# A change to a kernel

A Trainium2 kernel in Tile. Each change is traced through the code before it is run; then its result is given, and at the end why.

## The inputs

From the reference program:

~~~python
D_MODEL = 1024
BATCH = 1
SEQ = 512
DEPTH = 2
D_MIX = D_MODEL
MLA_HEADS = 8
QK_NOPE_DIM = 64
QK_ROPE_DIM = 32
V_HEAD_DIM = 64
Q_LORA_RANK = 256
KV_LORA_RANK = 128
MLA_WIDTH = MLA_HEADS * V_HEAD_DIM
ROPE_THETA = 10000.0
Q_BLOCK = 128
SSM_WIDTH = D_MIX - MLA_WIDTH
SSM_GROUP = 16
SSM_GROUPS = SSM_WIDTH // SSM_GROUP
SSM_STATE = 64
DT_MIN = 0.001
DT_MAX = 0.1
IN_WIDTH = Q_LORA_RANK + KV_LORA_RANK + QK_ROPE_DIM + SSM_WIDTH
MEM_LEN = 256
X_HEADS = 4
X_HEAD_DIM = D_MODEL // X_HEADS
D_FF = -(-8 * D_MODEL // (3 * 256)) * 256
EPS = 1e-6
kernel_name = 'hybrid_mla_s5_memory_decoder'
~~~

The reference program's inputs, by name, type and shape:

~~~text
x: float32 [1, 512, 1024]
mem: float32 [1, 256, 1024]
positions: int32 [1, 512]
norm_mix_g: float32 [2, 1024]
w_in: float32 [2, 1024, 928]
q_norm_g: float32 [2, 256]
w_uq: float32 [2, 256, 768]
kv_norm_g: float32 [2, 128]
w_ukv: float32 [2, 128, 1024]
ssm_lambda_re: float32 [2, 32, 64]
ssm_lambda_im: float32 [2, 32, 64]
ssm_log_dt: float32 [2, 32]
ssm_b_re: float32 [2, 32, 64, 16]
ssm_b_im: float32 [2, 32, 64, 16]
ssm_c_re: float32 [2, 32, 16, 64]
ssm_c_im: float32 [2, 32, 16, 64]
ssm_d: float32 [2, 512]
ssm_w_glu: float32 [2, 512, 512]
ssm_b_glu: float32 [2, 512]
attn_out_g: float32 [2, 512]
ssm_out_g: float32 [2, 512]
w_out: float32 [2, 1024, 1024]
norm_x_g: float32 [2, 1024]
mem_norm_g: float32 [2, 1024]
w_xq: float32 [2, 1024, 1024]
w_xkv: float32 [2, 1024, 2048]
w_xo: float32 [2, 1024, 1024]
norm_ffn_g: float32 [2, 1024]
w_gate: float32 [2, 1024, 2816]
w_up: float32 [2, 1024, 2816]
w_down: float32 [2, 2816, 1024]
final_norm_g: float32 [1024]
~~~

## The kernel

This version passes the check below. Parts that the changes do not touch are left out, as marked.

~~~python
import math
from contextlib import ExitStack
import numpy as np
import concourse.bass as bass
import concourse.tile as tile
from concourse import mybir
from concourse._compat import with_exitstack
F32 = mybir.dt.float32
F32R = mybir.dt.float32r
I32 = mybir.dt.int32
AF = mybir.ActivationFunctionType
ALU = mybir.AluOpType
PSUM = bass.MemoryType.PSUM
DRAM = bass.MemoryType.DRAM
DM, S, L, MEM = 1024, 512, 2, 256
H, NOPE, ROPE, VD = 8, 64, 32, 64
QR, KVR = 256, 128
G, GC, ST = 32, 16, 64
DFF = 2816
NFF = DFF // 128
XH, XD = 4, 256
EPS = 1e-6
THETA = 10000.0
T = 8
NJ = S // T
KT = DM // 128
COLS = {}
# ... lines 28 to 31 left out
    _c += _w
NCOL = _c
CID, CMASK, CE, CE16, CROPE = 0, 128, 256, 384, 400
NCONST = 416
MAGIC = 12582912.0
TWO_PI = 2.0 * math.pi
PI_A = 6.28125
PI_B = float(np.float32(np.floor((TWO_PI - PI_A) * 2.0 ** 21) / 2.0 ** 21))
PI_C = TWO_PI - PI_A - PI_B
PI_LIM = 3.1415925
FF_CHUNKS = ((0, 8), (8, 7), (15, 7))
# ... lines 43 to 46 left out
def lay_out(v):
# ... lines 48 to 51 left out
    out["pos"] = np.tile(v["positions"].reshape(1, S), (128, 1))
    const = np.zeros((128, NCONST), np.float32)
# ... lines 54 to 56 left out
    const[:64, CE:CE + 128] = (r[:64, None] % 32 == r[None, :] % 32)
    const[:, CE16:CE16 + 16] = (r[:, None] % 16 == r[None, :16])
    freqs = np.float32(THETA) ** (-np.arange(0, ROPE, 2, dtype=np.float32) / np.float32(ROPE))
    for base, c in ((0, CROPE), (64, CROPE + 4)):
        for i in range(64):
            p = base + i
            const[p, c] = freqs[i % 16]
            const[p, c + 1] = -1.0 if i < 32 else 0.0
            const[p, c + 2] = 0.0 if i < 32 else (-1.0 if i % 32 < 16 else 1.0)
            const[p, c + 3] = math.pi / 2 if i < 32 else 0.0
    out["const"] = const
    def col(a):
        return a.reshape(L, -1, 128).transpose(0, 2, 1)
# ... lines 70 to 73 left out
    def state(a):
        return a.reshape(L, G // 2, 2 * ST).transpose(0, 2, 1)
    ldt = np.broadcast_to(v["ssm_log_dt"][:, :, None], (L, G, ST))
    def mat(a):
        return a.reshape(L, G // 2, 2 * ST, GC).transpose(0, 2, 1, 3).reshape(L, 128, (G // 2) * GC)
# ... lines 79 to 115 left out
class Trunk:
    def __init__(self, ctx, tc, A, out, depth=L, dbg=None):
        self.tc, self.nc, self.A, self.out, self.dbg = tc, tc.nc, A, out, dbg or {}
        self.sb = ctx.enter_context(tc.tile_pool(name="sb", bufs=1))
        self.ps = ctx.enter_context(tc.tile_pool(name="ps", bufs=1, space=PSUM))
        self.dr = ctx.enter_context(tc.tile_pool(name="dr", bufs=1, space=DRAM))
        self.depth = depth
        self.n = 0
    BUFS = {"raw": 2, "whi": 2, "wlo": 2, "hi": 20, "lo": 20, "tmp": 6, "R": 4, "s5b": 6, "s5w": 3, "P": 2,
            "mm": 4, "s": 2, "t": 2, "sm": 8, "stat": 4, "sc": 3}
    def t(self, shape, tag, dtype=F32, name=None):
        self.n += 1
        return self.sb.tile(list(shape), dtype, tag=tag, name=name or f"{tag}{self.n}", bufs=self.BUFS.get(tag, 1))
    def p(self, tag):
        self.n += 1
        return self.ps.tile([128, 512], F32, tag=tag, name=f"{tag}{self.n}", bufs=self.BUFS[tag])
    def dram(self, shape, name):
        return self.dr.tile(list(shape), F32, tag=name, name=name)
    def load_w(self, ap):
        nc, width = self.nc, ap.shape[-1]
        raw = self.t([128, 1024], "raw")
        hi = self.t([128, 1024], "whi", F32R)
        lo = self.t([128, 1024], "wlo", F32R)
        raw, hi, lo = raw[:, :width], hi[:, :width], lo[:, :width]
# ... lines 140 to 143 left out
    def mm3(self, ps, pairs):
        n = len(pairs)
        for i, ((wh, wl), (xh, xl)) in enumerate(pairs):
            self.nc.tensor.matmul(ps, wh, xh, start=i == 0, stop=False)
            self.nc.tensor.matmul(ps, wh, xl, start=False, stop=False)
            last = self.nc.tensor.matmul(ps, wl, xh, start=False, stop=i == n - 1)
        return last
    def after(self, ins, dep):
        if dep is not None:
            self.tc.add_manual_dep(ins.ins, dep.ins.name,
# ... lines 154 to 156 left out
    def slot(self):
        return self.t([128, 512], "hi", F32R), self.t([128, 512], "lo", F32R)
    def split(self, src, scale=None, out=None, lo_eng=None, dep=None):
        nc = self.nc
        eng = lo_eng or nc.vector
        hi, lo = out or self.slot()
        if scale is None:
            a = nc.scalar.activation(hi, src, AF.Copy)
            b = eng.tensor_tensor(lo, src, hi.bitcast(F32), ALU.subtract)
        else:
            a = nc.scalar.activation(hi, src, AF.Copy, scale=scale)
            b = eng.scalar_tensor_tensor(lo, src, scale, hi.bitcast(F32), ALU.mult, ALU.subtract)
        self.after(a, dep)
        self.after(b, dep)
        return hi, lo
    def load_w_slots(self, ap):
        raw = self.t([128, 1024], "raw")
        width = ap.shape[-1]
        self.nc.sync.dma_start(raw[:, :width], ap)
        return [self.split(raw[:, c:c + 512]) for c in range(0, width, 512)]
    def stats(self, tiles, dim, bcast=True, add_eng=None):
        nc = self.nc
        n = tiles[0].shape[-1]
        nb = n // 128
        acc = self.t([128, 512], "tmp")[:, :n]
        for i, x in enumerate(tiles):
            if i == 0:
                nc.scalar.activation(acc, x, AF.Square)
            else:
                sq = self.t([128, 512], "tmp")[:, :n]
                nc.scalar.activation(sq, x, AF.Square)
                (add_eng or nc.gpsimd).tensor_tensor(acc, acc, sq, ALU.add)
        ps = self.p("t")
        for b in range(nb):
            nc.tensor.matmul(ps[:, b:b + 1], acc[:, b * 128:(b + 1) * 128], self.ones[:, 0:1], start=True, stop=True)
        ms = self.t([128, 4], "stat")[:, :nb]
        nc.vector.tensor_scalar(ms, ps[:, :nb], 1.0 / dim, EPS, ALU.mult, ALU.add)
        col = self.t([128, 4], "stat")[:, :nb]
        nc.gpsimd.tensor_tensor(col, ms, self.mhalf[:, :nb], ALU.pow)
        if not bcast:
            return col, None
        dg = self.t([128, 4, 128], "tmp")[:, :nb]
        nc.vector.tensor_tensor(dg, self.ident.unsqueeze(1).to_broadcast([128, nb, 128]),
                                col.unsqueeze(2).to_broadcast([128, nb, 128]), ALU.mult)
        ps2 = self.p("t")[:, :n]
        nc.tensor.matmul(ps2, self.ones, dg.rearrange("p a b -> p (a b)"), start=True, stop=True)
        R = self.t([128, 512], "R")[:, :n]
        nc.scalar.activation(R, ps2, AF.Copy)
        return col, R
    def setup(self):
        nc, A = self.nc, self.A
# ... lines 208 to 225 left out
        nc.scalar.activation(self.maskr, c[:, CMASK:CMASK + 128], AF.Copy)
    def rope_tables(self):
        nc, c = self.nc, self.c
        pos = self.t([128, 512], "tmp", I32)
        nc.sync.dma_start(pos, self.A["pos"])
        posf = self.t([128, 512], "tmp")
        nc.vector.tensor_copy(posf, pos)
        self.base = []
        for par, c0, r0 in ((0, CROPE + 4, 64), (1, CROPE, 0)):
            b = self.t([128, 512], f"base{par}")
            rr = slice(r0, r0 + 64)
            nc.vector.memset(b[64 - r0:128 - r0], 1.0)
            ang = self.t([128, 512], "tmp")
            nc.vector.tensor_scalar(ang[rr], posf[rr], c[rr, c0:c0 + 1], None, ALU.mult)
            red = self.reduce(ang[rr], self.t([128, 512], "tmp")[rr], self.t([128, 512], "tmp")[rr])
            ab = self.t([128, 512], "tmp")[rr]
            nc.vector.scalar_tensor_tensor(ab, red, -1.0, red, ALU.mult, ALU.max)
            nc.vector.tensor_scalar(ab, ab, c[rr, c0 + 1:c0 + 2], c[rr, c0 + 3:c0 + 4], ALU.mult, ALU.add)
            nc.vector.scalar_tensor_tensor(ab, red, c[rr, c0 + 2:c0 + 3], ab, ALU.mult, ALU.add)
            nc.scalar.activation(b[rr], ab, AF.Sin)
            self.base.append(b)
    def load_h(self, src, split=False):
        self.hs = []
        for b in range(2):
            ht = self.t([128, 4, S], "s5b")
            if split:
                for k in range(4):
                    self.nc.sync.dma_start(ht[:, k], src[4 * b + k])
            else:
                self.nc.sync.dma_start(ht, src[4 * b:4 * b + 4].rearrange("k p t -> p k t"))
            self.hs += [ht[:, k] for k in range(4)]
    def reduce(self, ang, k, r):
        nc = self.nc
        nc.vector.tensor_scalar(k, ang, 1.0 / TWO_PI, MAGIC, ALU.mult, ALU.add)
        nc.vector.tensor_scalar(k, k, MAGIC, None, ALU.subtract)
        nc.vector.scalar_tensor_tensor(r, k, -PI_A, ang, ALU.mult, ALU.add)
        nc.vector.scalar_tensor_tensor(r, k, -PI_B, r, ALU.mult, ALU.add)
        nc.vector.scalar_tensor_tensor(r, k, -PI_C, r, ALU.mult, ALU.add)
        nc.vector.tensor_scalar(r, r, PI_LIM, -PI_LIM, ALU.min, ALU.max)
        return r
    def mem_stats(self):
        nc = self.nc
        acc = self.t([128, 512], "tmp")[:, :MEM]
        for k in range(KT):
            if k % 2 == 0:
                mem = self.t([128, 2, MEM], "tmp")
                nc.sync.dma_start(mem, self.A["memT"][k:k + 2].rearrange("k p m -> p k m"))
            if k == 0:
                nc.scalar.activation(acc, mem[:, 0, :], AF.Square)
            else:
                sq = self.t([128, 512], "tmp")[:, :MEM]
                nc.scalar.activation(sq, mem[:, k % 2, :], AF.Square)
                nc.gpsimd.tensor_tensor(acc, acc, sq, ALU.add)
        ps = self.p("t")
        for b in range(2):
            nc.tensor.matmul(ps[:, b:b + 1], acc[:, b * 128:(b + 1) * 128], self.ones[:, 0:1], start=True, stop=True)
        ms = self.t([128, 4], "stat")[:, :2]
        nc.vector.tensor_scalar(ms, ps[:, :2], 1.0 / DM, EPS, ALU.mult, ALU.add)
        self.mcol = self.t([128, 2], "mcol")
        nc.gpsimd.tensor_tensor(self.mcol, ms, self.mhalf[:, :2], ALU.pow)
        dg = self.t([128, 4, 128], "tmp")[:, :2]
        nc.vector.tensor_tensor(dg, self.ident.unsqueeze(1).to_broadcast([128, 2, 128]),
                                self.mcol.unsqueeze(2).to_broadcast([128, 2, 128]), ALU.mult)
        ps2 = self.p("t")[:, :MEM]
        nc.tensor.matmul(ps2, self.ones, dg.rearrange("p a b -> p (a b)"), start=True, stop=True)
        self.mR = self.t([128, MEM], "mR")
        nc.scalar.activation(self.mR, ps2, AF.Copy)
    def s5_params(self, l):
        nc, V, P = self.nc, self.nc.vector, self.nc.gpsimd
        slot = self.t([128, 2048], "s5b")
# ... lines 296 to 305 left out
        Bre, Bim, Cre, Cim = (pk[:, 48 + i * 256:48 + (i + 1) * 256].rearrange("p (q c) -> p q c", c=16)
                              for i in range(4))
# ... lines 308 to 312 left out
        k, r, ab, sn, cs = sl(), sl(), sl(), sl(), sl()
# ... lines 314 to 319 left out
        Q = slot2[:, :960].rearrange("p (q w) -> p q w", q=4)
        pw = slot2[:, 960:1536].rearrange("p (x t q) -> p x t q", x=4, t=9)
        Pre, Pim, Are, Aim = pw[:, 0], pw[:, 1], pw[:, 2], pw[:, 3]
        t1, t2 = sl(4), sl(4)
# ... lines 324 to 360 left out
        Bbr, Bbi = bb[:, 0], bb[:, 1]
        def f(x):
            return x.unsqueeze(2).to_broadcast([128, 16, 16])
        w = self.t([128, 16, 16], "tmp")
        V.tensor_tensor(Bbr, f(fr), Bre, ALU.mult)
        V.tensor_tensor(w, f(fi), Bim, ALU.mult)
        V.tensor_tensor(Bbr, Bbr, w, ALU.subtract)
        w = self.t([128, 16, 16], "tmp")
        V.tensor_tensor(Bbi, f(fr), Bim, ALU.mult)
        V.tensor_tensor(w, f(fi), Bre, ALU.mult)
        V.tensor_tensor(Bbi, Bbi, w, ALU.add)
        nCim = Cim
        V.tensor_scalar(nCim, Cim, -1.0, None, ALU.mult)
        bd = self.t([128, 2, 16, 2, 16], "s5b")
# ... lines 375 to 377 left out
            P.tensor_copy(bd[rr, :, :, g2, :], bb[rr])
        dBT, dCA, dQ = self.dram([2, 4, 128, 512], f"dBT{l}"), self.dram([2, 4, 128, 512], f"dCA{l}"), \
            self.dram([512, 240], f"dQ{l}")
        psK = self.p("t")
        n = 0
        for q in range(4):
            qs = slice(4 * q, 4 * q + 4)
            def pb(x, lo, m):
                return x[:, lo:lo + m, qs].rearrange("p t q -> p q t").unsqueeze(3).to_broadcast([128, 4, m, 16])
            def cb(x, m):
                return x[:, qs, :].unsqueeze(2).to_broadcast([128, 4, m, 16])
            for ri in range(2):
                E = V if ri == 0 else P
                bt = self.t([128, 4, 8, 16], "tmp")
                tt = self.t([128, 4, 8, 16], "tmp")
                x, y, op = (Bbr, Bbi, ALU.subtract) if ri == 0 else (Bbi, Bbr, ALU.add)
                self.bmul(E, bt, Pre, 0, 8, x, qs)
                self.bmul(E, tt, Pim, 0, 8, y, qs)
                E.tensor_tensor(bt, bt, tt, op)
                pt = self.p("t")
                for i in range(4):
                    nc.tensor.transpose(pt[:, i * 128:(i + 1) * 128], bt[:, i].rearrange("p a b -> p (a b)"),
                                        self.ident)
                bs = self.t([128, 512], "s5w")
                nc.scalar.activation(bs, pt, AF.Copy)
                nc.sync.dma_start(dBT[ri, q], bs)
            cas = []
            for ri in range(2):
                E = V if ri == 0 else P
                ca = self.t([128, 4, 9, 16], "tmp")
                tt = self.t([128, 4, 9, 16], "tmp")
                x, y, op = (Cre, nCim, ALU.add) if ri == 0 else (nCim, Cre, ALU.subtract)
                self.bmul(E, ca, Pre, 0, 9, x, qs)
                self.bmul(E, tt, Pim, 0, 9, y, qs)
                E.tensor_tensor(ca, ca, tt, op)
                nc.sync.dma_start(dCA[ri, q].rearrange("p (q c) -> p q c", q=4),
                                  ca.rearrange("p q t c -> p q (t c)")[:, :, 16:144])
                cas.append(ca)
            for i in range(4):
                for ri in range(2):
                    nc.tensor.matmul(psK[32 * i:32 * i + 32, q * 128:(q + 1) * 128],
                                     bd[:, ri, 4 * q + i].rearrange("p a b -> p (a b)"),
                                     cas[ri][:, i, 0:8].rearrange("p t c -> p (t c)"),
                                     start=ri == 0, stop=ri == 1)
        P.memset(Q[:, :, 0:112], 0.0)
        nc.scalar.activation(Q[:, :, 112:240], psK.rearrange("p (q c) -> p q c", q=4), AF.Copy)
        e16 = self.c[:, CE16:CE16 + 16]
# ... lines 425 to 427 left out
        sa = self.t([128, 2, 9, 16], "s5A")
        V.tensor_copy(sa, pw[:, 2:4])
        self.s5 = (dBT, dCA, dQ, sa)
    def bmul(self, E, out, pw, lo, m, x, qs):
        E.tensor_tensor(out, pw[:, lo:lo + m, qs].rearrange("p t q -> p q t").unsqueeze(3).to_broadcast([128, 4, m, 16]),
                        x[:, qs, :].unsqueeze(2).to_broadcast([128, 4, m, 16]), ALU.mult)
    def g(self, l, name, k):
        o, w = COLS[name]
        return self.gn[:, l, o + k:o + k + 1]
    def normed(self, l, name):
        hs = self.hs
        _, R = self.stats(hs, DM)
        return [self.split(hs[k], self.g(l, name, k)) for k in range(KT)], R
    def mm_block(self, ap, X, ps, m=128):
        hi, lo = self.load_w(ap)
        self.mm3(ps, [((hi[:, k * m:(k + 1) * m], lo[:, k * m:(k + 1) * m]), X[k]) for k in range(len(X))])
    def in_proj(self, l):
        nc, A = self.nc, self.A
        X, R = self.normed(l, "mix")
# ... lines 447 to 460 left out
    def in_proj2(self, l, X, R):
        nc, A = self.nc, self.A
        ps = self.p("mm")
        self.mm_block(A["w_ckv"][l, 0], X, ps)
        ckv = self.t([128, 512], "tmp")
        nc.vector.tensor_tensor(ckv, ps, R, ALU.mult)
        self.kvcol, self.kvR = self.stats([ckv], KVR)
        self.ckv = self.split(ckv, self.g(l, "kv", 0))
        ps = self.p("mm")[:64]
        self.mm_block(A["w_kr"][l, 0], X, ps, 64)
        kr = self.t([128, 512], "tmp")[:64]
        nc.vector.tensor_tensor(kr, ps, R[:64], ALU.mult)
        nc.vector.tensor_tensor(kr, kr, self.base[1][:64], ALU.mult)
        ps = self.p("t")
        nc.tensor.matmul(ps, self.c[:64, CE:CE + 128], kr, start=True, stop=True)
        self.krot = self.t([128, 512], "tmp")
        nc.scalar.activation(self.krot, ps, AF.Copy)
        cqs = []
        self.cq = []
        for m in range(2):
            ps = self.p("mm")
            self.mm_block(A["w_cq"][l, m], X, ps)
            cq = self.t([128, 512], "tmp")
            nc.vector.tensor_tensor(cq, ps, R, ALU.mult)
            cqs.append(cq)
            self.cq.append(self.split(cq, self.g(l, "q", m)))
        _, Rq = self.stats(cqs, QR, add_eng=nc.vector)
        self.Rq = []
        for par in range(2):
            r = self.t([128, 512], "R")
            nc.vector.scalar_tensor_tensor(r, Rq, (NOPE + ROPE) ** -0.5, self.base[par], ALU.mult, ALU.mult)
            self.Rq.append(r)
    def mla_prep(self, l):
        nc, A = self.nc, self.A
        krh, krl = self.split(self.krot)
        wk, wv = self.load_w_slots(A["w_ukv"][l])
        vs = []
        for tb in range(4):
            ps = self.p("mm")
            ts = slice(tb * 128, (tb + 1) * 128)
            self.mm3(ps, [((self.ckv[0][:, ts], self.ckv[1][:, ts]), wv)])
            vs.append(self.split(ps, self.kvcol[:, tb:tb + 1]))
        a_all = self.t([128, 4, 512], "s5b")
        a_out = [a_all[:, k] for k in range(4)]
        self.mla_state = (krh, krl, wk, vs, a_out)
        self.done = []
        return a_out
    def mla_pair(self, l, pairs):
        nc, A = self.nc, self.A
        krh, krl, wk, vs, a_out = self.mla_state
        for pair in pairs:
            (wq,) = self.load_w_slots(A["w_uq"][l, pair])
            ps = self.p("mm")
            cs = slice(pair * 128, (pair + 1) * 128)
            self.mm3(ps, [((wk[0][:, cs], wk[1][:, cs]), self.ckv)])
            kf = self.t([128, 512], "tmp")
            nc.vector.tensor_tensor(kf, ps, self.kvR, ALU.mult)
            outs = []
            for par in range(2):
                hd = pair * 2 + par
                dep = self.done[hd - 2] if hd >= 2 else None
                nr = slice(64 * par, 64 * par + 64)
                rr = slice(64 - 64 * par, 128 - 64 * par)
                kh, kl = self.slot()
# ... lines 525 to 544 left out
                for I in range(2):
# ... lines 546 to 554 left out
                    for b in range(I + 1):
# ... lines 556 to 563 left out
                        T_ = self.slot()
# ... lines 565 to 570 left out
                            nc.tensor.matmul(o, vh, ph, start=kb == 0, stop=False)
                            nc.tensor.matmul(o, vh, pl, start=False, stop=False)
                            last = nc.tensor.matmul(o, vl, ph, start=False, stop=kb == i1)
                self.done.append(last)
                outs.append(po)
            a = a_out[pair]
            nc.scalar.activation(a[0:64], outs[0][0:64], AF.Copy)
            nc.vector.tensor_copy(a[64:128], outs[1][64:128])
    def softmax(self, ps):
        nc = self.nc
        n = ps.shape[-1]
        st = self.t([128, 4], "sm")
        nc.vector.tensor_reduce(st[:, 0:1], ps, mybir.AxisListType.X, ALU.max, negate=True)
        p = self.t([128, 512], "P")[:, :n]
        nc.scalar.activation(p, ps, AF.Exp, bias=st[:, 0:1], accum_out=st[:, 1:2])
        nc.vector.reciprocal(st[:, 2:3], st[:, 1:2])
        nc.vector.tensor_scalar(p, p, st[:, 2:3], None, ALU.mult)
        return p
    def s5_scan(self, l):
        nc, V, P = self.nc, self.nc.vector, self.nc.gpsimd
        dBT, dCA, dQ, sa = self.s5
        X = self.t([128, 2, 16, 8, 8], "s5b")
        Xf = X.rearrange("p r q a b -> p r q (a b)")
        for hf in range(2):
            for ri in range(2):
                ps = self.p("s")
                for qq in range(2):
                    q = hf * 2 + qq
                    w = self.t([128, 512], "s5w")
                    nc.sync.dma_start(w, dBT[ri, q])
                    for i in range(4):
                        for g2 in range(2):
                            nc.tensor.matmul(ps[g2 * 64:g2 * 64 + 64, (qq * 4 + i) * 64:(qq * 4 + i + 1) * 64],
                                             w[:, i * 128 + g2 * 64:i * 128 + g2 * 64 + 64],
                                             self.U2[:, (q * 4 + i) * 2 + g2, :], start=True, stop=True)
                nc.scalar.activation(Xf[:, ri, hf * 8:hf * 8 + 8], ps.rearrange("p (q j) -> p q j", j=64), AF.Copy)
        Are, Aim = sa[:, 0], sa[:, 1]
        nAim = self.t([128, 9, 16], "nAim")
        V.tensor_scalar(nAim, Aim, -1.0, None, ALU.mult)
        def step(dst, src, k, nj):
            t1 = self.t([128, 2, 16, 8], "sc")[:, :, :, :nj]
            t2 = self.t([128, 2, 16, 8], "sc")[:, :, :, :nj]
            def c(x):
                return x[:, k].unsqueeze(2).to_broadcast([128, 16, nj])
            for ri in range(2):
                V.tensor_tensor(t1[:, ri], src[:, ri], c(Are), ALU.mult)
            V.tensor_tensor(t2[:, 0], src[:, 1], c(nAim), ALU.mult)
            V.tensor_tensor(t2[:, 1], src[:, 0], c(Aim), ALU.mult)
            V.tensor_tensor(t1, t1, t2, ALU.add)
            V.tensor_tensor(dst, dst, t1, ALU.add)
        for i in range(1, 8):
            step(X[:, :, :, :, i], X[:, :, :, :, i - 1], 1, 8)
        Sj = self.t([128, 2, 16, 8], "Sj")
        V.memset(Sj[:, :, :, 0:1], 0.0)
        V.tensor_copy(Sj[:, :, :, 1:8], X[:, :, :, 0:7, 7])
        for J in range(1, 7):
            step(Sj[:, :, :, J + 1:J + 2], Sj[:, :, :, J:J + 1], 8, 1)
        W = self.t([128, 2, 16, 8, 8], "s5b")
        def ab(x, ps):
            return x[:, 0:8, ps].rearrange("p i q -> p q i").unsqueeze(2).to_broadcast([128, 8, 8, 8])
        def sb(x):
            return x.unsqueeze(3).to_broadcast([128, 8, 8, 8])
        for hf in range(2):
            hs = slice(hf * 8, hf * 8 + 8)
            for ri, (c2, E) in enumerate(((nAim, V), (Aim, P))):
                t2 = self.t([128, 8, 8, 8], "tmp")
                E.tensor_tensor(W[:, ri, hs], ab(Are, hs), sb(Sj[:, ri, hs]), ALU.mult)
                E.tensor_tensor(t2, ab(c2, hs), sb(Sj[:, 1 - ri, hs]), ALU.mult)
                E.tensor_tensor(W[:, ri, hs], W[:, ri, hs], t2, ALU.add)
                E.tensor_tensor(W[:, ri, hs, :, 1:8], W[:, ri, hs, :, 1:8], X[:, ri, hs, :, 0:7], ALU.add)
        self.W = W.rearrange("p r q a b -> p r q (a b)")
    def s5_m0(self, l):
        nc = self.nc
        dQ = self.s5[2]
        qv = dQ.rearrange("(g c) w -> c g w", c=16)
        self.m0 = []
        for hf in range(2):
            m0 = self.t([128, 16, 128], "s5b")
            for b in range(8):
                nc.sync.dma_start(m0[b * 16:(b + 1) * 16], qv[:, hf * 16:hf * 16 + 16, b * 16:b * 16 + 128])
            self.m0.append(m0)
    def s5_y(self, l):
        nc = self.nc
        dBT, dCA, dQ, sa = self.s5
        y = self.t([128, 32, 64], "s5b")
        dy = [self.dram([128, 16, 64], f"dy{l}_{i}") for i in range(2)]
        yv = y.rearrange("p (q g) j -> p q g j", g=2)
        for half in range(2):
            pss = [self.p("s") for _ in range(2)]
            for qq in range(2):
                q = half * 2 + qq
                ca = []
                for ri in range(2):
                    w = self.t([128, 512], "s5w")
                    nc.sync.dma_start(w, dCA[ri, q])
                    ca.append(w)
                if True:
                    for i in range(4):
                        o = [ps[:, (qq * 4 + i) * 64:(qq * 4 + i + 1) * 64] for ps in pss]
                        for ri in range(2):
                            for g2 in range(2):
                                rr = slice(g2 * 64, g2 * 64 + 64)
                                nc.tensor.matmul(o[g2], ca[ri][rr, i * 128:(i + 1) * 128],
                                                 self.W[rr, ri, q * 4 + i, :], start=ri == 0, stop=False)
                        for g2 in range(2):
                            gi = i * 2 + g2
                            nc.tensor.matmul(o[g2], self.m0[half][:, qq * 8 + gi, :], self.U2[:, q * 8 + gi, :],
                                             start=False, stop=True)
            for g2 in range(2):
                nc.scalar.activation(yv[:, half * 8:half * 8 + 8, g2, :],
                                     pss[g2].rearrange("p (q j) -> p q j", j=64), AF.Copy)
            gs = slice(half * 16, half * 16 + 16)
            nc.sync.dma_start(dy[half], y[:, gs])
            if half == 0:
                yS = self.t([128, 4, 8, 64], "s5b")
            for g8 in range(8):
                nc.sync.dma_start(yS[g8 * 16:(g8 + 1) * 16, half * 2:half * 2 + 2],
                                  dy[half].rearrange("(s c) (t g) j -> g c t s j", c=16, g=8)[g8])
        Gs = []
        for k in range(4):
            gl = self.t([128, 512], "tmp")
            nc.scalar.activation(gl, yS[:, k].rearrange("p s j -> p (s j)"), AF.Gelu_apprx_tanh)
            Gs.append(self.split(gl))
        self.yS, self.Gs = yS, Gs
    def s5_glu(self, l):
        nc, yS, Gs = self.nc, self.yS, self.Gs
        so_all = self.t([128, 4, 512], "s5b")
        s_out = [so_all[:, k] for k in range(4)]
        for half in range(2):
            wh, wl = self.load_w(self.A["w_glu"][l, half])
            for mm in range(2):
                m = half * 2 + mm
                ps = self.p("mm")
                self.mm3(ps, [((wh[:, mm * 512 + k * 128:mm * 512 + (k + 1) * 128],
                                wl[:, mm * 512 + k * 128:mm * 512 + (k + 1) * 128]), Gs[k]) for k in range(4)])
                sg = self.t([128, 512], "tmp")
                nc.scalar.activation(sg, ps, AF.Sigmoid, bias=self.g(l, "bglu", m))
                so = s_out[m]
                nc.vector.tensor_tensor(so.rearrange("p (j s) -> p s j", s=8), yS[:, m],
                                        sg.rearrange("p (s j) -> p s j", s=8), ALU.mult)
        return s_out
    def memg(self, l):
        nc = self.nc
        X = []
        for k in range(0, KT, 2):
            mem = self.t([128, 2, MEM], "tmp")
            nc.sync.dma_start(mem, self.A["memT"][k:k + 2].rearrange("k p m -> p k m"))
            hi, lo = self.slot()
            for j in range(2):
                cs = slice(j * 256, (j + 1) * 256)
                self.split(mem[:, j], self.g(l, "mem", k + j), out=(hi[:, cs], lo[:, cs]))
                X.append((hi[:, cs], lo[:, cs]))
        return X
    def xk_part(self, l):
        X = self.memg(l)
        self.xk = self.t([128, KT, MEM], "xk")
        for m in range(KT):
            ps = self.p("mm")[:, :MEM]
            self.mm_block(self.A["w_xk"][l, m], X, ps)
            self.nc.vector.tensor_tensor(self.xk[:, m], ps, self.mR, ALU.mult)
# ... lines 731 to 745 left out
    def residual(self, ps, m, spill=None):
        self.nc.vector.tensor_tensor(self.hs[m], ps, self.hs[m], ALU.add)
        if spill is not None:
            self.nc.sync.dma_start(spill[m], self.hs[m])
    def mix_out(self, l, a_out, s_out):
        nc = self.nc
        X = []
        self.load_h(self.A["xT"] if l == 0 else self.dh)
        for tiles, name in ((s_out, "ssm"), (a_out, "attn")):
            _, R = self.stats(tiles, 512)
# ... lines 756 to 764 left out
    def cross(self, l):
        nc, A = self.nc, self.A
        X, R = self.normed(l, "x")
# ... lines 768 to 772 left out
            nc.vector.scalar_tensor_tensor(qf, ps, XD ** -0.5, R, ALU.mult, ALU.mult)
            qs_.append(self.split(qf))
        O = []
        done = []
        mg = self.memg(l)
        for hd in range(XH):
            dep = done[hd - 2] if hd >= 2 else None
            K = self.split(self.xk[:, 2 * hd:2 * hd + 2, :].rearrange("p k m -> p (k m)"), lo_eng=nc.gpsimd, dep=dep)
            pts = []
            for i2 in range(2):
                ps = self.p("s")
# ... lines 784 to 811 left out
            for dt in range(2):
                ps = self.p("mm")
                c0 = (hd % 2) * 256 + dt * 128
                for i2 in range(2):
                    ms = [slice(mb * 256, (mb + 1) * 256) for mb in range(2)]
                    last = self.mm3(ps[:, ms[i2]], [
                        ((vsp[mb][0][:, c0:c0 + 128], vsp[mb][1][:, c0:c0 + 128]),
                         (pts[i2][0][:, ms[mb]], pts[i2][1][:, ms[mb]])) for mb in range(2)])
                of = self.t([128, 512], "tmp")
                nc.vector.tensor_copy(of, ps)
                O.append(self.split(of))
            done.append(last)
        for m in range(KT):
            ps = self.p("mm")
            self.mm_block(A["w_xo"][l, m], O, ps)
            self.residual(ps, m)
    def ffn(self, l):
        nc, A = self.nc, self.A
        if l + 1 < self.depth:
            self.dh = self.dram([KT, 128, S], f"dh{l}")
        X, R = self.normed(l, "ffn")
        for ci, (k0, nk) in enumerate(FF_CHUNKS):
            Ys = []
            for m in range(k0, k0 + nk):
                pg = self.p("mm")
                self.mm_block(A["w_gate"][l, m], X, pg)
                gf = self.t([128, 512], "tmp")
                nc.vector.tensor_tensor(gf, pg, R, ALU.mult)
                nc.scalar.activation(gf, gf, AF.Silu)
                pu = self.p("mm")
                self.mm_block(A["w_up"][l, m], X, pu)
                uf = self.t([128, 512], "tmp")
                nc.vector.tensor_tensor(uf, pu, R, ALU.mult)
                nc.gpsimd.tensor_tensor(uf, uf, gf, ALU.mult)
                Ys.append(self.split(uf))
            for m in range(KT):
                ps = self.p("mm")
                self.mm_block(A[f"w_down{ci}"][l, m], Ys, ps)
                self.residual(ps, m, self.dh if ci == len(FF_CHUNKS) - 1 and l + 1 < self.depth else None)
    def final(self):
        nc = self.nc
        hs = self.hs
        _, R = self.stats(hs, DM)
        for k in range(KT):
            nc.vector.scalar_tensor_tensor(hs[k], hs[k], self.fin[:, k:k + 1], R, ALU.mult, ALU.mult)
            nc.sync.dma_start(self.out[k], hs[k])
    def run(self):
        self.setup()
        for l in range(self.depth):
            X, R = self.in_proj(l)
            if l == 0:
                self.rope_tables()
                self.s5_params(0)
            self.s5_m0(l)
            self.in_proj2(l, X, R)
            a_out = self.mla_prep(l)
            self.s5_scan(l)
            self.s5_y(l)
            self.mla_pair(l, (0, 1))
            s_out = self.s5_glu(l)
            self.mla_pair(l, (2, 3))
            if l == 0:
                self.mem_stats()
            self.xk_part(l)
            self.mix_out(l, a_out, s_out)
            self.cross(l)
            if l + 1 < self.depth:
                self.s5_params(l + 1)
            self.ffn(l)
        self.final()
@with_exitstack
def trunk(ctx: ExitStack, tc: tile.TileContext, A: dict, out: bass.AP, depth: int = L):
    Trunk(ctx, tc, A, out, depth).run()
def kernel(**inputs):
# ... lines 886 to 889 left out
    A = {n: nc.dram_tensor(n, a.shape, mybir.dt.from_np(a.dtype), kind="ExternalInput").ap() for n, a in arrays.items()}
    out = nc.dram_tensor("outT", (KT, 128, S), F32, kind="ExternalOutput").ap()
# ... lines 892 to 896 left out
~~~

## The check

Each version is built for the chip and then run in the instruction-level simulator with its race detector on. The run must end, and the outputs must be finite and agree with the reference within bounds. A version can fail by a data race, a semaphore race, a deadlock, NaN or inf, wrong values, a read of memory that it has not written, or a refusal by the build. The simulator fills memory that was never written with NaN and refuses most reads of bytes that still belong to an earlier tile. Tile gives a tile its slot at its first write; tiles of one tag take their slots in the order in which the code first writes them, while other ready work may be reordered; a deadlock over slots is found when the kernel is built. The race detector takes semaphore waits and drains, with what follows from them, as order. Queue order serves between TensorE's matmuls and transposes, except in the row-tile case below; on another engine it does not order a compute instruction's write after an earlier compute instruction's read, whatever the distance. It also counts as data races, when nothing orders them, two engines on one PSUM bank and 32-partition quadrant, reads included; two matmuls from different row tiles of one tiling mode into one bank and quadrant; and two Pool instructions in which different Q7 cores both read or both write the same 16 partitions, the cores being counted from each operand's start partition. A wait on an engine's compute instruction covers its earlier compute instructions. Most reads of SBUF or PSUM bytes last written under another tensor's name are refused, padding included.

## Change 1, to the kernel above

~~~diff
--- before.py
+++ after.py
@@ -32,7 +32,7 @@
     _c += _w
 NCOL = _c
 CID, CMASK, CE, CE16, CROPE = 0, 128, 256, 384, 400
-NCONST = 416
+NCONST = 404
 MAGIC = 12582912.0
 TWO_PI = 2.0 * math.pi
 PI_A = 6.28125
@@ -57,13 +57,11 @@
     const[:64, CE:CE + 128] = (r[:64, None] % 32 == r[None, :] % 32)
     const[:, CE16:CE16 + 16] = (r[:, None] % 16 == r[None, :16])
     freqs = np.float32(THETA) ** (-np.arange(0, ROPE, 2, dtype=np.float32) / np.float32(ROPE))
-    for base, c in ((0, CROPE), (64, CROPE + 4)):
-        for i in range(64):
-            p = base + i
-            const[p, c] = freqs[i % 16]
-            const[p, c + 1] = -1.0 if i < 32 else 0.0
-            const[p, c + 2] = 0.0 if i < 32 else (-1.0 if i % 32 < 16 else 1.0)
-            const[p, c + 3] = math.pi / 2 if i < 32 else 0.0
+    for p in range(128):
+        i = p % 64
+        const[p, CROPE:CROPE + 4] = (freqs[i % 16], -1.0 if i < 32 else 0.0,
+                                     0.0 if i < 32 else (-1.0 if i % 32 < 16 else 1.0),
+                                     math.pi / 2 if i < 32 else 0.0)
     out["const"] = const
     def col(a):
         return a.reshape(L, -1, 128).transpose(0, 2, 1)
@@ -121,7 +119,7 @@
         self.dr = ctx.enter_context(tc.tile_pool(name="dr", bufs=1, space=DRAM))
         self.depth = depth
         self.n = 0
-    BUFS = {"raw": 2, "whi": 2, "wlo": 2, "hi": 20, "lo": 20, "tmp": 6, "R": 4, "s5b": 6, "s5w": 3, "P": 2,
+    BUFS = {"raw": 2, "whi": 2, "wlo": 2, "hi": 20, "lo": 20, "tmp": 5, "tmps": 2, "R": 4, "s5b": 6, "s5w": 3, "P": 2,
             "mm": 4, "s": 2, "t": 2, "sm": 8, "stat": 4, "sc": 3}
     def t(self, shape, tag, dtype=F32, name=None):
         self.n += 1
@@ -174,16 +172,16 @@
         width = ap.shape[-1]
         self.nc.sync.dma_start(raw[:, :width], ap)
         return [self.split(raw[:, c:c + 512]) for c in range(0, width, 512)]
-    def stats(self, tiles, dim, bcast=True, add_eng=None):
+    def stats(self, tiles, dim, add_eng=None, tag="tmp"):
         nc = self.nc
         n = tiles[0].shape[-1]
         nb = n // 128
-        acc = self.t([128, 512], "tmp")[:, :n]
+        acc = self.t([128, 512], tag)[:, :n]
         for i, x in enumerate(tiles):
             if i == 0:
                 nc.scalar.activation(acc, x, AF.Square)
             else:
-                sq = self.t([128, 512], "tmp")[:, :n]
+                sq = self.t([128, 512], tag)[:, :n]
                 nc.scalar.activation(sq, x, AF.Square)
                 (add_eng or nc.gpsimd).tensor_tensor(acc, acc, sq, ALU.add)
         ps = self.p("t")
@@ -193,9 +191,7 @@
         nc.vector.tensor_scalar(ms, ps[:, :nb], 1.0 / dim, EPS, ALU.mult, ALU.add)
         col = self.t([128, 4], "stat")[:, :nb]
         nc.gpsimd.tensor_tensor(col, ms, self.mhalf[:, :nb], ALU.pow)
-        if not bcast:
-            return col, None
-        dg = self.t([128, 4, 128], "tmp")[:, :nb]
+        dg = self.t([128, 4, 128], tag)[:, :nb]
         nc.vector.tensor_tensor(dg, self.ident.unsqueeze(1).to_broadcast([128, nb, 128]),
                                 col.unsqueeze(2).to_broadcast([128, nb, 128]), ALU.mult)
         ps2 = self.p("t")[:, :n]
@@ -226,23 +222,21 @@
         nc.scalar.activation(self.maskr, c[:, CMASK:CMASK + 128], AF.Copy)
     def rope_tables(self):
         nc, c = self.nc, self.c
-        pos = self.t([128, 512], "tmp", I32)
+        pos = self.t([128, 512], "tmps", I32)
         nc.sync.dma_start(pos, self.A["pos"])
-        posf = self.t([128, 512], "tmp")
+        w = self.t([128, 4, 512], "s5b")
+        posf, ang, k, r = (w[:, i] for i in range(4))
         nc.vector.tensor_copy(posf, pos)
+        nc.vector.tensor_scalar(ang, posf, c[:, CROPE:CROPE + 1], None, ALU.mult)
+        self.reduce(ang, k, r)
+        nc.vector.scalar_tensor_tensor(ang, r, -1.0, r, ALU.mult, ALU.max)
+        nc.vector.tensor_scalar(ang, ang, c[:, CROPE + 1:CROPE + 2], c[:, CROPE + 3:CROPE + 4], ALU.mult, ALU.add)
+        nc.vector.scalar_tensor_tensor(ang, r, c[:, CROPE + 2:CROPE + 3], ang, ALU.mult, ALU.add)
         self.base = []
-        for par, c0, r0 in ((0, CROPE + 4, 64), (1, CROPE, 0)):
-            b = self.t([128, 512], f"base{par}")
-            rr = slice(r0, r0 + 64)
+        for r0 in (64, 0):
+            b = self.t([128, 512], f"base{r0}")
             nc.vector.memset(b[64 - r0:128 - r0], 1.0)
-            ang = self.t([128, 512], "tmp")
-            nc.vector.tensor_scalar(ang[rr], posf[rr], c[rr, c0:c0 + 1], None, ALU.mult)
-            red = self.reduce(ang[rr], self.t([128, 512], "tmp")[rr], self.t([128, 512], "tmp")[rr])
-            ab = self.t([128, 512], "tmp")[rr]
-            nc.vector.scalar_tensor_tensor(ab, red, -1.0, red, ALU.mult, ALU.max)
-            nc.vector.tensor_scalar(ab, ab, c[rr, c0 + 1:c0 + 2], c[rr, c0 + 3:c0 + 4], ALU.mult, ALU.add)
-            nc.vector.scalar_tensor_tensor(ab, red, c[rr, c0 + 2:c0 + 3], ab, ALU.mult, ALU.add)
-            nc.scalar.activation(b[rr], ab, AF.Sin)
+            nc.scalar.activation(b[r0:r0 + 64], ang[r0:r0 + 64], AF.Sin)
             self.base.append(b)
     def load_h(self, src, split=False):
         self.hs = []
@@ -265,15 +259,15 @@
         return r
     def mem_stats(self):
         nc = self.nc
-        acc = self.t([128, 512], "tmp")[:, :MEM]
+        acc = self.t([128, 512], "tmps")[:, :MEM]
         for k in range(KT):
             if k % 2 == 0:
-                mem = self.t([128, 2, MEM], "tmp")
+                mem = self.t([128, 2, MEM], "tmps")
                 nc.sync.dma_start(mem, self.A["memT"][k:k + 2].rearrange("k p m -> p k m"))
             if k == 0:
                 nc.scalar.activation(acc, mem[:, 0, :], AF.Square)
             else:
-                sq = self.t([128, 512], "tmp")[:, :MEM]
+                sq = self.t([128, 512], "tmps")[:, :MEM]
                 nc.scalar.activation(sq, mem[:, k % 2, :], AF.Square)
                 nc.gpsimd.tensor_tensor(acc, acc, sq, ALU.add)
         ps = self.p("t")
@@ -283,7 +277,7 @@
         nc.vector.tensor_scalar(ms, ps[:, :2], 1.0 / DM, EPS, ALU.mult, ALU.add)
         self.mcol = self.t([128, 2], "mcol")
         nc.gpsimd.tensor_tensor(self.mcol, ms, self.mhalf[:, :2], ALU.pow)
-        dg = self.t([128, 4, 128], "tmp")[:, :2]
+        dg = self.t([128, 4, 128], "tmps")[:, :2]
         nc.vector.tensor_tensor(dg, self.ident.unsqueeze(1).to_broadcast([128, 2, 128]),
                                 self.mcol.unsqueeze(2).to_broadcast([128, 2, 128]), ALU.mult)
         ps2 = self.p("t")[:, :MEM]
@@ -361,11 +355,11 @@
         Bbr, Bbi = bb[:, 0], bb[:, 1]
         def f(x):
             return x.unsqueeze(2).to_broadcast([128, 16, 16])
-        w = self.t([128, 16, 16], "tmp")
+        w = self.t([128, 16, 16], "tmps")
         V.tensor_tensor(Bbr, f(fr), Bre, ALU.mult)
         V.tensor_tensor(w, f(fi), Bim, ALU.mult)
         V.tensor_tensor(Bbr, Bbr, w, ALU.subtract)
-        w = self.t([128, 16, 16], "tmp")
+        w = self.t([128, 16, 16], "tmps")
         V.tensor_tensor(Bbi, f(fr), Bim, ALU.mult)
         V.tensor_tensor(w, f(fi), Bre, ALU.mult)
         V.tensor_tensor(Bbi, Bbi, w, ALU.add)
@@ -378,47 +372,45 @@
             P.tensor_copy(bd[rr, :, :, g2, :], bb[rr])
         dBT, dCA, dQ = self.dram([2, 4, 128, 512], f"dBT{l}"), self.dram([2, 4, 128, 512], f"dCA{l}"), \
             self.dram([512, 240], f"dQ{l}")
-        psK = self.p("t")
-        n = 0
         for q in range(4):
             qs = slice(4 * q, 4 * q + 4)
-            def pb(x, lo, m):
-                return x[:, lo:lo + m, qs].rearrange("p t q -> p q t").unsqueeze(3).to_broadcast([128, 4, m, 16])
-            def cb(x, m):
-                return x[:, qs, :].unsqueeze(2).to_broadcast([128, 4, m, 16])
             for ri in range(2):
                 E = V if ri == 0 else P
-                bt = self.t([128, 4, 8, 16], "tmp")
-                tt = self.t([128, 4, 8, 16], "tmp")
+                bt = self.t([128, 4, 8, 16], "s5w")
+                tt = self.t([128, 4, 8, 16], "tmps")
                 x, y, op = (Bbr, Bbi, ALU.subtract) if ri == 0 else (Bbi, Bbr, ALU.add)
                 self.bmul(E, bt, Pre, 0, 8, x, qs)
                 self.bmul(E, tt, Pim, 0, 8, y, qs)
                 E.tensor_tensor(bt, bt, tt, op)
-                pt = self.p("t")
+                pt = self.p("s")
                 for i in range(4):
                     nc.tensor.transpose(pt[:, i * 128:(i + 1) * 128], bt[:, i].rearrange("p a b -> p (a b)"),
                                         self.ident)
                 bs = self.t([128, 512], "s5w")
                 nc.scalar.activation(bs, pt, AF.Copy)
                 nc.sync.dma_start(dBT[ri, q], bs)
+        psK = self.p("s")
+        for q in range(4):
+            qs = slice(4 * q, 4 * q + 4)
             cas = []
             for ri in range(2):
                 E = V if ri == 0 else P
-                ca = self.t([128, 4, 9, 16], "tmp")
-                tt = self.t([128, 4, 9, 16], "tmp")
+                ca = self.t([128, 4, 8, 16], "s5w")
+                tt = self.t([128, 4, 8, 16], "tmps")
                 x, y, op = (Cre, nCim, ALU.add) if ri == 0 else (nCim, Cre, ALU.subtract)
-                self.bmul(E, ca, Pre, 0, 9, x, qs)
-                self.bmul(E, tt, Pim, 0, 9, y, qs)
+                self.bmul(E, ca, Pre, 1, 8, x, qs)
+                self.bmul(E, tt, Pim, 1, 8, y, qs)
                 E.tensor_tensor(ca, ca, tt, op)
-                nc.sync.dma_start(dCA[ri, q].rearrange("p (q c) -> p q c", q=4),
-                                  ca.rearrange("p q t c -> p q (t c)")[:, :, 16:144])
+                nc.sync.dma_start(dCA[ri, q], ca.rearrange("p q t c -> p (q t c)"))
                 cas.append(ca)
             for i in range(4):
-                for ri in range(2):
-                    nc.tensor.matmul(psK[32 * i:32 * i + 32, q * 128:(q + 1) * 128],
-                                     bd[:, ri, 4 * q + i].rearrange("p a b -> p (a b)"),
-                                     cas[ri][:, i, 0:8].rearrange("p t c -> p (t c)"),
-                                     start=ri == 0, stop=ri == 1)
+                o = psK[32 * i:32 * i + 32, q * 128:(q + 1) * 128]
+                for t0, t1 in ((0, 1), (1, 8)):
+                    for ri in range(2):
+                        rhs = (Cre, nCim)[ri][:, 4 * q + i] if t0 == 0 else \
+                            cas[ri][:, i, 0:7].rearrange("p t c -> p (t c)")
+                        nc.tensor.matmul(o[:, t0 * 16:t1 * 16], bd[:, ri, 4 * q + i].rearrange("p a b -> p (a b)"),
+                                         rhs, start=ri == 0, stop=ri == 1)
         P.memset(Q[:, :, 0:112], 0.0)
         nc.scalar.activation(Q[:, :, 112:240], psK.rearrange("p (q c) -> p q c", q=4), AF.Copy)
         e16 = self.c[:, CE16:CE16 + 16]
@@ -503,22 +495,22 @@
         a_all = self.t([128, 4, 512], "s5b")
         a_out = [a_all[:, k] for k in range(4)]
         self.mla_state = (krh, krl, wk, vs, a_out)
-        self.done = []
         return a_out
-    def mla_pair(self, l, pairs):
+    def mla_head(self, l, hd):
         nc, A = self.nc, self.A
         krh, krl, wk, vs, a_out = self.mla_state
-        for pair in pairs:
-            (wq,) = self.load_w_slots(A["w_uq"][l, pair])
+        pair, par = hd // 2, hd % 2
+        if par == 0:
+            (self.wq,) = self.load_w_slots(A["w_uq"][l, pair])
             ps = self.p("mm")
             cs = slice(pair * 128, (pair + 1) * 128)
             self.mm3(ps, [((wk[0][:, cs], wk[1][:, cs]), self.ckv)])
-            kf = self.t([128, 512], "tmp")
-            nc.vector.tensor_tensor(kf, ps, self.kvR, ALU.mult)
-            outs = []
-            for par in range(2):
-                hd = pair * 2 + par
-                dep = self.done[hd - 2] if hd >= 2 else None
+            self.kf = self.t([128, 512], "tmp")
+            nc.vector.tensor_tensor(self.kf, ps, self.kvR, ALU.mult)
+        wq, kf = self.wq, self.kf
+        if True:
+            if True:
+                dep = None
                 nr = slice(64 * par, 64 * par + 64)
                 rr = slice(64 - 64 * par, 128 - 64 * par)
                 kh, kl = self.slot()
@@ -571,11 +563,11 @@
                             nc.tensor.matmul(o, vh, ph, start=kb == 0, stop=False)
                             nc.tensor.matmul(o, vh, pl, start=False, stop=False)
                             last = nc.tensor.matmul(o, vl, ph, start=False, stop=kb == i1)
-                self.done.append(last)
-                outs.append(po)
-            a = a_out[pair]
-            nc.scalar.activation(a[0:64], outs[0][0:64], AF.Copy)
-            nc.vector.tensor_copy(a[64:128], outs[1][64:128])
+                a = a_out[pair]
+                if par == 0:
+                    nc.scalar.activation(a[0:64], po[0:64], AF.Copy)
+                else:
+                    nc.vector.tensor_copy(a[64:128], po[64:128])
     def softmax(self, ps):
         nc = self.nc
         n = ps.shape[-1]
@@ -586,9 +578,9 @@
         nc.vector.reciprocal(st[:, 2:3], st[:, 1:2])
         nc.vector.tensor_scalar(p, p, st[:, 2:3], None, ALU.mult)
         return p
-    def s5_scan(self, l):
-        nc, V, P = self.nc, self.nc.vector, self.nc.gpsimd
-        dBT, dCA, dQ, sa = self.s5
+    def s5_v(self, l):
+        nc = self.nc
+        dBT = self.s5[0]
         X = self.t([128, 2, 16, 8, 8], "s5b")
         Xf = X.rearrange("p r q a b -> p r q (a b)")
         for hf in range(2):
@@ -604,6 +596,10 @@
                                              w[:, i * 128 + g2 * 64:i * 128 + g2 * 64 + 64],
                                              self.U2[:, (q * 4 + i) * 2 + g2, :], start=True, stop=True)
                 nc.scalar.activation(Xf[:, ri, hf * 8:hf * 8 + 8], ps.rearrange("p (q j) -> p q j", j=64), AF.Copy)
+        self.X = X
+    def s5_scan(self, l):
+        nc, V, P = self.nc, self.nc.vector, self.nc.gpsimd
+        sa, X = self.s5[3], self.X
         Are, Aim = sa[:, 0], sa[:, 1]
         nAim = self.t([128, 9, 16], "nAim")
         V.tensor_scalar(nAim, Aim, -1.0, None, ALU.mult)
@@ -633,7 +629,7 @@
         for hf in range(2):
             hs = slice(hf * 8, hf * 8 + 8)
             for ri, (c2, E) in enumerate(((nAim, V), (Aim, P))):
-                t2 = self.t([128, 8, 8, 8], "tmp")
+                t2 = self.t([128, 8, 8, 8], "tmps")
                 E.tensor_tensor(W[:, ri, hs], ab(Are, hs), sb(Sj[:, ri, hs]), ALU.mult)
                 E.tensor_tensor(t2, ab(c2, hs), sb(Sj[:, 1 - ri, hs]), ALU.mult)
                 E.tensor_tensor(W[:, ri, hs], W[:, ri, hs], t2, ALU.add)
@@ -686,12 +682,15 @@
             for g8 in range(8):
                 nc.sync.dma_start(yS[g8 * 16:(g8 + 1) * 16, half * 2:half * 2 + 2],
                                   dy[half].rearrange("(s c) (t g) j -> g c t s j", c=16, g=8)[g8])
+        self.yS = yS
+    def s5_gelu(self, l):
+        nc, yS = self.nc, self.yS
         Gs = []
         for k in range(4):
-            gl = self.t([128, 512], "tmp")
+            gl = self.t([128, 512], "tmps")
             nc.scalar.activation(gl, yS[:, k].rearrange("p s j -> p (s j)"), AF.Gelu_apprx_tanh)
             Gs.append(self.split(gl))
-        self.yS, self.Gs = yS, Gs
+        self.Gs = Gs
     def s5_glu(self, l):
         nc, yS, Gs = self.nc, self.yS, self.Gs
         so_all = self.t([128, 4, 512], "s5b")
@@ -703,7 +702,7 @@
                 ps = self.p("mm")
                 self.mm3(ps, [((wh[:, mm * 512 + k * 128:mm * 512 + (k + 1) * 128],
                                 wl[:, mm * 512 + k * 128:mm * 512 + (k + 1) * 128]), Gs[k]) for k in range(4)])
-                sg = self.t([128, 512], "tmp")
+                sg = self.t([128, 512], "tmps")
                 nc.scalar.activation(sg, ps, AF.Sigmoid, bias=self.g(l, "bglu", m))
                 so = s_out[m]
                 nc.vector.tensor_tensor(so.rearrange("p (j s) -> p s j", s=8), yS[:, m],
@@ -713,7 +712,7 @@
         nc = self.nc
         X = []
         for k in range(0, KT, 2):
-            mem = self.t([128, 2, MEM], "tmp")
+            mem = self.t([128, 2, MEM], "tmps")
             nc.sync.dma_start(mem, self.A["memT"][k:k + 2].rearrange("k p m -> p k m"))
             hi, lo = self.slot()
             for j in range(2):
@@ -721,10 +720,10 @@
                 self.split(mem[:, j], self.g(l, "mem", k + j), out=(hi[:, cs], lo[:, cs]))
                 X.append((hi[:, cs], lo[:, cs]))
         return X
-    def xk_part(self, l):
-        X = self.memg(l)
-        self.xk = self.t([128, KT, MEM], "xk")
-        for m in range(KT):
+    def xk_part(self, l, X, ms):
+        if ms[0] == 0:
+            self.xk = self.t([128, KT, MEM], "xk")
+        for m in ms:
             ps = self.p("mm")[:, :MEM]
             self.mm_block(self.A["w_xk"][l, m], X, ps)
             self.nc.vector.tensor_tensor(self.xk[:, m], ps, self.mR, ALU.mult)
@@ -773,11 +772,9 @@
             nc.vector.scalar_tensor_tensor(qf, ps, XD ** -0.5, R, ALU.mult, ALU.mult)
             qs_.append(self.split(qf))
         O = []
-        done = []
         mg = self.memg(l)
         for hd in range(XH):
-            dep = done[hd - 2] if hd >= 2 else None
-            K = self.split(self.xk[:, 2 * hd:2 * hd + 2, :].rearrange("p k m -> p (k m)"), lo_eng=nc.gpsimd, dep=dep)
+            K = self.split(self.xk[:, 2 * hd:2 * hd + 2, :].rearrange("p k m -> p (k m)"), lo_eng=nc.gpsimd)
             pts = []
             for i2 in range(2):
                 ps = self.p("s")
@@ -814,18 +811,17 @@
                 c0 = (hd % 2) * 256 + dt * 128
                 for i2 in range(2):
                     ms = [slice(mb * 256, (mb + 1) * 256) for mb in range(2)]
-                    last = self.mm3(ps[:, ms[i2]], [
+                    self.mm3(ps[:, ms[i2]], [
                         ((vsp[mb][0][:, c0:c0 + 128], vsp[mb][1][:, c0:c0 + 128]),
                          (pts[i2][0][:, ms[mb]], pts[i2][1][:, ms[mb]])) for mb in range(2)])
                 of = self.t([128, 512], "tmp")
                 nc.vector.tensor_copy(of, ps)
                 O.append(self.split(of))
-            done.append(last)
         for m in range(KT):
             ps = self.p("mm")
             self.mm_block(A["w_xo"][l, m], O, ps)
             self.residual(ps, m)
-    def ffn(self, l):
+    def ffn(self, l, hook):
         nc, A = self.nc, self.A
         if l + 1 < self.depth:
             self.dh = self.dram([KT, 128, S], f"dh{l}")
@@ -844,6 +840,8 @@
                 nc.vector.tensor_tensor(uf, pu, R, ALU.mult)
                 nc.gpsimd.tensor_tensor(uf, uf, gf, ALU.mult)
                 Ys.append(self.split(uf))
+            if ci == 0:
+                hook()
             for m in range(KT):
                 ps = self.p("mm")
                 self.mm_block(A[f"w_down{ci}"][l, m], Ys, ps)
@@ -861,23 +859,27 @@
             X, R = self.in_proj(l)
             if l == 0:
                 self.rope_tables()
+            self.in_proj2(l, X, R)
+            mg = self.memg(l)
+            if l == 0:
                 self.s5_params(0)
+                self.mem_stats()
             self.s5_m0(l)
-            self.in_proj2(l, X, R)
+            self.s5_v(l)
             a_out = self.mla_prep(l)
             self.s5_scan(l)
-            self.s5_y(l)
-            self.mla_pair(l, (0, 1))
-            s_out = self.s5_glu(l)
-            self.mla_pair(l, (2, 3))
-            if l == 0:
-                self.mem_stats()
-            self.xk_part(l)
+            for hd in range(H):
+                self.mla_head(l, hd)
+                self.xk_part(l, mg, [hd])
+                if hd == 1:
+                    self.s5_y(l)
+                if hd == 3:
+                    self.s5_gelu(l)
+                if hd == 5:
+                    s_out = self.s5_glu(l)
             self.mix_out(l, a_out, s_out)
             self.cross(l)
-            if l + 1 < self.depth:
-                self.s5_params(l + 1)
-            self.ffn(l)
+            self.ffn(l, lambda: self.s5_params(l + 1) if l + 1 < self.depth else None)
         self.final()
 @with_exitstack
 def trunk(ctx: ExitStack, tc: tile.TileContext, A: dict, out: bass.AP, depth: int = L):
~~~

### Trace

1. The hunks in order.
 - `NCONST = 404`: four rope columns instead of eight; the const array is narrower.
 - `lay_out`: one loop over 128 partitions writes CROPE..CROPE+3.
 - `BUFS`: `"tmp": 5`, new tag `"tmps": 2`.
 - `stats`: `bcast` removed, `tag` parameter added.
 - `rope_tables`: full 128-partition work in one "s5b" tile, `pos` in "tmps", bases named base64 and base0.
 - `mem_stats`: acc, mem, sq and dg move from "tmp" to "tmps".
 - `s5_params`: w and tt move to "tmps", bt and ca to "s5w", pt and psK to PSUM tag "s"; q loop split; ca has 8 powers; the psK matmuls are split in two column ranges.
 - `mla_pair` becomes `mla_head`; `done` deps dropped.
 - `s5_scan` split into `s5_v` and `s5_scan`; `s5_y` split with `s5_gelu`; t2, gl, sg and memg's mem use "tmps".
 - `xk_part` takes X and ms; `cross` drops deps; `ffn` takes a hook; `run` is reordered.

2. Rope constants. The old columns CROPE (partitions 0..63) and CROPE+4 (64..127) both held the values for i = 0..63. The new loop uses `i = p % 64`, so partition 70 gets i = 6, as before with base 64. CROPE+3 = 403 < 404. Column widths close.

3. Rope tables. Is `base[1]` still the one with rope in 0..63? The loop `for r0 in (64, 0)` appends r0 = 64 first (ones in `b[0:64]`, Sin in 64..127), then r0 = 0 (ones in 64..127, Sin in 0..63). That is the old order, and `self.base[1][:64]` reads Sin rows. `ang`, `k` and `r` are separate quarters of w, and each is written before it is read. `reduce` returns r in place and the following line reads r. No fault here. The tag "s5b" holds at most the two hs tiles, uS, U2 and w, within 6.

4. `stats`: with tag "tmp" at 5 slots it needs acc, sq, then dg; two inputs such as cqs may be live too. For `stats(cqs, ...)` the live tiles are two cq, krot (if not yet split), acc and sq: 5 of 5. krot's reader, `self.split(self.krot)` in `mla_prep`, comes later, so krot is live through it. ckv and kr are free once their own readers finish. dg comes after the last sq is released by the add, so the peak is 5. It fits exactly.

5. `s5_params` slots. For bt/tt, "tmps" holds one tt per round and is released by `E.tensor_tensor(bt, bt, tt, op)`. "s5w" (3) holds bt and bs: bt is released after the transposes, bs after its DMA. In the second loop, the two ca per q are released by DMA and matmuls; the third slot serves the next q. psK takes one of two "s" slots, first written after all pt. The two w tiles die at once. All of these drain.

6. The psK matmuls. For power 0, Pre = 1 and Pim = 0 should give ca = Cre for ri 0 and nCim for ri 1 (nCim*1 - Cre*0), which is what `(Cre, nCim)[ri][:, 4 * q + i]` supplies, [128, 16]. For powers 1..7 `cas[ri][:, i, 0:7]` holds 7 × 16 = 112 columns, to `o[:, 16:128]`. The groups open and close one after another: the start of the second clears bits, but the first is already complete, so its data stays. dCA formerly took columns 16:144, powers 1..8; ca now holds exactly powers 1..8, 512 columns. The initial values of Pre lie in left-out lines, so that identity rests on the old formula.

7. `mem_stats`, now with "tmps" of 2 slots. The body is run by hand.
 - k = 0: `mem = self.t([128, 2, MEM], "tmps")`, first written by the `dma_start`: takes the first slot. `nc.scalar.activation(acc, mem[:, 0, :], AF.Square)` first writes acc: second slot. acc was asked for earlier, but its slot is taken here.
 - k = 1: no new mem, since `k % 2 == 0` is false. `sq = self.t([128, 512], "tmps")` is first written by `nc.scalar.activation(sq, mem[:, k % 2, :], AF.Square)`. It needs a third slot.
 Can either slot be free by then? mem is released only after all its accessors, and that same activation reads `mem[:, 1, :]`, so mem's release waits on the instruction that needs the slot. acc is read by `nc.gpsimd.tensor_tensor(acc, acc, sq, ALU.add)`, which needs sq, and later by the `ps[:, b:b + 1]` matmuls. Neither slot can come free first.

8. Could the count be different? `t` passes `bufs=self.BUFS.get(tag, 1)`, so "tmps" is 2 whatever the tile's shape; each of the three is its own `t()` call, giving its own tile. In the old code the tag "tmp" had 6, so three at once fitted. A slice such as `[:, :MEM]` does not split a slot. Reordering cannot help, because the cycle is the activation waiting on a release that waits on the activation itself. The call `self.mem_stats()` is made in `run` at l = 0, so the path is always taken.

9. Earlier blocks on "tmps". `rope_tables` uses pos alone. `memg(l)` has one mem per two k, read by the splits and then free; two slots suffice. `s5_params(0)` closes by step 5. So tiles before `mem_stats` all drain, and the block first appears there.

10. Remaining places, briefly. `s5_gelu` and `s5_glu` hold one "tmps" tile per round. The t2 tiles of `s5_scan` drain per round. In "s5b", the worst point is `s5_y`: two m0, W, a_all, y and yS = 6, with X released after the scan; U2 is held too, but the first m0 is read for the last time before yS is first written, so the count stays 6. `xk_part` writes `self.xk` from `ms[0] == 0` on, so it exists before hd = 1. The hook calls `s5_params(l + 1)` inside the same trip of the loop, so l is right. The inner lines of the head and of `mix_out` are left out.

11. Space. "tmp" slots were sized by [128, 4, 9, 16], 2304 B; now 2048 B: 6 × 2304 = 13824 B against 7 × 2048 = 14336 B, a growth of 512 B per partition, less 32 B for the padded constants. The total cannot be formed from the printed lines; the growth is small.

12. Weighing. Step 7's cycle holds on every schedule: sq's first write needs a slot of a two-slot tag whose holders are mem, read by that write, and acc, needed after it. Slots are assigned while the kernel is built, so the forecast is a deadlock found by the build, before any simulated run could show a race or wrong values. Nothing else traced fails for certain.

Verdict before the run: it deadlocks (chance of passing: 3 in 100).

### Result

The version deadlocked.

~~~text
DeadlockException: Deadlock detected!
Tile Sj1495_7512 (needed by I-7513, InstMemset from kernel.py::620) is waiting for a slot of tag 'Sj' of pool 'sb' (bufs=1); all of that tag's slots are held by Sj243_1114.
Tile raw407_1878 (needed by I-1881, InstDMACopy from kernel.py::138) is waiting for a slot of tag 'raw' of pool 'sb' (bufs=2); all of that tag's slots are held by raw343_1619, raw376_1739.
Tile whi377_1740 (needed by I-1743, InstActivation from kernel.py::139) is waiting for a slot of tag 'whi' of pool 'sb' (bufs=2); all of that tag's slots are held by whi296_1308, whi327_1447.
Tile tmps177_862 (needed by I-863, InstActivation from kernel.py::271) is waiting for a slot of tag 'tmps' of pool 'sb' (bufs=2); all of that tag's slots are held by tmps175_858, tmps176_859.
Tile s5w335_1512 (needed by I-1513, InstDMACopy from kernel.py::661) is waiting for a slot of tag 's5w' of pool 'sb' (bufs=3); all of that tag's slots are held by s5w332_1482, s5w333_1484, s5w334_1510.
Tile P284_1265 (needed by I-1266, InstActivation from kernel.py::577) is waiting for a slot of tag 'P' of pool 'sb' (bufs=2); all of that tag's slots are held by P275_1229, P277_1235.
If the tiles on a line above must be live at the same time, raise bufs= for their tag or give some of them another tag.
  line 894, in kernel: with tile.TileContext(nc, schedule_with_timeline_sim=True) as tc:
~~~

## Trying a fix

Step 7 found it: tmps177_862 is sq at k = 1, needed by I-863; tmps175_858 is acc, tmps176_859 mem. One needs another tag. Likewise, Gs held across heads 4 and 5 beside the early `mg` likely overfills the 20 "hi" slots, so `s5_gelu` moves beside `s5_glu`.

~~~diff
--- before.py
+++ after.py
@@ -260,5 +260,5 @@
     def mem_stats(self):
         nc = self.nc
-        acc = self.t([128, 512], "tmps")[:, :MEM]
+        acc = self.t([128, 512], "tmp")[:, :MEM]
         for k in range(KT):
             if k % 2 == 0:
@@ -874,7 +874,6 @@
                 if hd == 1:
                     self.s5_y(l)
-                if hd == 3:
+                if hd == 5:
                     self.s5_gelu(l)
-                if hd == 5:
                     s_out = self.s5_glu(l)
             self.mix_out(l, a_out, s_out)
~~~

With acc in "tmp", mem and sq fit the two "tmps" slots; of five "tmp" slots only krot and acc stay held there. No space is added. Without Gs, heads hold likely 13 "hi" slots for cq, ckv, krot, wk, vs and mg, plus about four passing ones; Gs then drains through the GLU. Hidden lines of the head and of `cross`, with one "tmp" slot fewer, and races unseen so far remain the risk. Chance of passing: 70 in 100.

The patched version passed the check.

The run confirms that the patched version builds and passes the check; it was not run on a chip. The `acc` hunk cures the cycle. "One needs another tag" is false: sq can be written in place in mem. The "hi" count was a guess at left-out lines, and no message names that tag. The two hunks were run together, and that run does not show whether the `s5_gelu` move was needed. It gives up the placing of `s5_gelu` between heads 3 and 4, which the reported cycle does not ask for.

## Why change 1 failed

The deciding rule comes from `"tmps": 2` together with the stated slot rule: a tile takes its slot at its first write, and the slot passes on only after the tile's last use. The first write of a new tile that reads one holder of a full two-slot tag, while the last use of the other holder depends on that write, therefore waits on itself. The six slots of "tmp" protected these lines before the change.

On a chip. The build stops while the instructions are being ordered, so no program exists and nothing reaches a chip.

The trace in hindsight. Step 7 decided it, with step 8 ruling out another slot count.

Step 10's count holds at "the worst point is `s5_y`: two m0, W, a_all, y and yS = 6" only with U2 added and the first m0 released before yS is first written: U2, two m0, W, a_all and y are six, and X must be released before y takes its slot.

Step 4's five live "tmp" tiles recount correctly. Step 11's 13824 B and 14336 B also recount, and the growth is 512 B.

Step 6 rested on left-out lines for power 0; the patched version keeps those matmuls and passes, which settles that doubt for the check.

To carry over. When tiles move to a tag with fewer slots, count for each loop trip the tiles still to be read when the next one is first written, the source of that very write included.
